# A change to a kernel

A Trainium2 kernel in raw Bass. Each change is traced through the code before it is run; then its result is given, and at the end why.

## The inputs

From the reference program:

~~~python
D_MODEL = 1024
BATCH = 1
SEQ = 256
DEPTH = 2
CHUNK = 64
Q_BLOCK = 128
HEAD_DIM = 64
N_HEADS_TOTAL = D_MODEL // HEAD_DIM
N_HEADS_B = N_HEADS_TOTAL // 4
N_HEADS_A = (N_HEADS_TOTAL - N_HEADS_B) // 2
N_HEADS_C = N_HEADS_TOTAL - N_HEADS_A - N_HEADS_B
DIFF_QK_DIM = HEAD_DIM // 2
DIFF_V_DIM = HEAD_DIM
WIDTH_A = N_HEADS_A * HEAD_DIM
WIDTH_B = N_HEADS_B * DIFF_V_DIM
WIDTH_C = N_HEADS_C * HEAD_DIM
B_QK_WIDTH = N_HEADS_B * 2 * DIFF_QK_DIM
D_MIX = WIDTH_A + WIDTH_B + WIDTH_C
IN_COLS = 3 * WIDTH_A + 2 * B_QK_WIDTH + WIDTH_B + 3 * WIDTH_C
LEFT_CHUNKS = 8
BAND = (LEFT_CHUNKS + 1) * CHUNK
REL_CLIP = 128
D_FF = 2816
NORM_EPS = 1e-6
NEG_INF = -1e30
FFN_RESIDUAL_WEIGHT = 0.5
MEM_LEN = 256
NSA_HEADS = 8
NSA_GROUPS = 2
NSA_HEAD_DIM = 64
CMP_BLOCK = 32
CMP_STRIDE = 16
CMP_HIDDEN = 4 * NSA_HEAD_DIM
SEL_BLOCK = 64
N_SEL = 16
WINDOW = 512
NSA_QBLOCK = 64
FORCE_SCORE = 1e4
GLA_HEADS = 4
GLA_HEAD_DK = 64
GLA_HEAD_DV = 128
GLA_RANK = 16
GLA_TAU = 16.0
def setup_inputs(seed=0):
    out = dict(first_inputs(seed))
    for name, value in second_inputs(seed + 1).items():
        if name != "x":
            out[name + "_2"] = value
    return out
def setup_inputs(seed=0):
    import zlib
    import numpy as np
    out = dict(_drawn_inputs(seed))
    spreads = {}
    factors = {'diff_lambda_q1': 3.687,
     'diff_lambda_k1': 8.0,
     'mem_2': 2.956,
     'ln_mix_2': 8.0,
     'b_merge_2': 8.0,
     'nsa_q_norm_2': 8.0,
     'nsa_k_norm_2': 8.0,
     'cmp_pe_2': 30.772,
     'gla_b_gate_2': 8.0,
     'gla_norm_2': 8.0,
     'mem_norm_2': 8.0,
     'mem_w_kv_2': 2.824,
     'mem_q_norm_2': 8.0,
     'mem_k_norm_2': 8.0,
     'ln_mlp_2': 5.934}
    for name, (base, spread) in spreads.items():
        noise = np.random.default_rng([zlib.crc32(name.encode()), seed]).standard_normal(out[name].shape)
        drawn = base * np.exp(spread * noise) if base else spread * noise
        out[name] = jnp.asarray(drawn.astype(out[name].dtype))
    for name, factor in factors.items():
        out[name] = (out[name] * factor).astype(out[name].dtype)
    return out
~~~

## The kernel

This version passes the check below. Parts that the changes do not touch are left out, as marked.

~~~python
import math
from collections import Counter
from contextlib import ExitStack
from dataclasses import dataclass
from typing import Any
import numpy as np
import concourse.bass as bass
from concourse import mybir
F32 = mybir.dt.float32
F32R = mybir.dt.float32r
I32 = mybir.dt.int32
ALU = mybir.AluOpType
ACT = mybir.ActivationFunctionType
AX = mybir.AxisListType
P = 128
S = 256
MT = S // P
D = 1024
KD = D // P
L = 2
EPS = 1e-6
# ... lines 22 to 29 stand in the diff
COLS1 = 3072
QKV_A, QKV_B, QKV_C = 768 + 1152, 0, 768
OUT_ORDER = (3, 4, 5, 6, 7, 0, 1, 2)
FFN_PIECES = FFN_STRIPS * 6
PIECES1 = 2 * FFN_PIECES + COLS1 // 512 * 4 + KD
MLP_STRIPS = 4096 // 512
N_CMP = 15
PIECES2 = 2 * 4 + 13 * 4 + 12 + KD + MLP_STRIPS * 8
PIECES = L * (PIECES1 + PIECES2)
LEVELS = (128, 64, 32, 16, 8, 4, 2, 1)
SCORE, TURNED, OUT = (4, 5), 6, 7
SEG = ((0, P), (P, S))
BLOCKS = (0, P, 2 * P)
HEAD_COL = {"stick": QKV_C, "band": QKV_A}
NSA_UNITS = 17
Y1_EVENT = {3: 1, 4: 1, 5: 2, 6: 3, 7: 4, 0: 5, 1: 6, 2: 7}
Y2_EVENT = {0: 1, 1: 2, 2: 3, 3: 4, 8: 5, 9: 6, 10: 7, 11: 8, 4: 9, 5: 9, 6: 10, 7: 10}
def mix1_order():
    order, work = [], []
    def between(n=1):
        for _ in range(n):
            if work:
                order.append(work.pop(0))
    diff = [("qk", "diff")] + [("unit", "diff", t) for t in range(10)] + [("diff_norm", i) for i in range(3)]
    stick = [("qk", "stick")] + [("unit", "stick", t) for t in range(8)]
    band = [("qk", "band")] + [("unit", "band", t) for t in range(8)]
    for i in range(COLS1 // 512):
        for j in range(4):
            order.append(("strip", i, j))
            if j < 3:
                between()
        order.append(("take", i))
        work += {0: diff, 3: stick, 5: band}.get(i, [])
        between(min(i, 2))
    made = {3: 1, 4: 1, 5: 2, 6: 3, 7: 4, 0: 5, 1: 6, 2: 7}
    ready = lambda: sum(s in order for s in (("diff_norm", 2),)) + sum(
        ("unit", k, t) in order for k in ("stick", "band") for t in (3, 5, 7))
    for i, kt in enumerate(OUT_ORDER[:-2]):
        while ready() < made[kt]:
            between()
        order.append(("rows", i, kt))
        between()
    between(len(work))
    order.append(("last_rows",))
    return order
STRIPS2 = ("nk", "nq", "z3", "mk", "mq", "mv", "gqk", "gv") + ("merge",) * 6 + ("gr",)
Y2_TILE = {2: 0, 1: 4, 0: 8}
BRANCHES = (2, 0, 1)
ROWS2 = {2: 0, 0: 0, 1: 4}
def mix2_work():
    windows, prep, mem, memory_in, gla, nsa = (
        [(name, i) for i in range(9)] for name in ("windows", "prep", "mem", "memory_in", "gla", "nsa"))
    cmp = [("cmp", k // 4, k % 4) for k in range(8)]
    mu = [("mem_unit", t) for t in range(6)]
    gu = [[("gla_unit", hp, t) for t in range(5)] for hp in range(2)]
    decay = [[("decay", hp, i) for i in range(4)] for hp in range(2)]
    nu = [("nsa_unit", t) for t in range(NSA_UNITS + 2)]
    none = ()
    return {
        "nk": (none, none, none, none),
        "nq": (none, [memory_in[0]], none, [memory_in[1]]),
        "z3": ([prep[0], windows[0]], [memory_in[2]], [prep[1], windows[1]], [prep[2]]),
        "mk": (none, [prep[3]], none, [cmp[0], mem[0]]),
        "mq": ([cmp[1], mem[1]], [cmp[2], mem[2]], [cmp[3], mem[3]], [cmp[4], mem[4]]),
        "mv": ([mem[8], cmp[5], mem[5]], [cmp[6], mem[6]], [cmp[7], ("take_cmp",), mem[7]], [mu[0]]),
        "gqk": ([mu[1], nsa[0]], [mu[2]], [mu[3], nsa[1]], [nsa[6], nsa[2]]),
        "gv": ([mu[4], nsa[3]], [gla[0]], [mu[5], nsa[4]], [gla[1], nsa[5]]),
        ("merge", 0): ([nu[0], gla[2]], [decay[0][0]], [nu[1], decay[0][1]], [decay[0][2]]),
        ("merge", 1): ([nu[2], decay[0][3]], [nu[3]], [gu[0][0]], [nu[4]]),
        ("merge", 2): ([gu[0][1]], [nu[5]], [gu[0][2]], [nu[6]]),
        ("merge", 3): ([gu[0][3]], [nu[7]], [gu[0][4], decay[1][0]], [nu[8], decay[1][1]]),
        ("merge", 4): ([nu[9], decay[1][2]], [nu[10]], [nu[11], decay[1][3]], [nu[12]]),
        ("merge", 5): ([gu[1][0]], [nu[13]], [gu[1][1]], [nu[14]]),
        "gr": ([gu[1][2]], [nu[15]], [gu[1][3]], [nu[16]]),
        ("rows", 2): ([nu[17], gu[1][4]], [nu[18]], [gla[3]], [gla[4]]),
        ("rows", 0): ([gla[5]], [gla[6]], [gla[7]], none),
        ("rows", 1): (none, none),
    }
def mix2_order():
    order, merges, work = [], 0, mix2_work()
    for i, name in enumerate(STRIPS2):
        behind = work[(name, merges) if name == "merge" else name]
        merges += name == "merge"
        for j in range(4):
            order.append(("strip", i, j))
            if j == 3:
                order.append(("take", i))
            order += behind[j]
    for b in BRANCHES:
        for i, steps in enumerate(work["rows", b]):
            order.append(("rows", b, i))
            if b == 2 and i < 3:
                order.append(("gate", BRANCHES[i]))
            if i == 3:
                order += [("branch", b, m) for m in range(MT)]
            order += steps
    order.append(("last_branch",))
    return order
def mix2_pieces():
    steps = [step for step in mix2_order() if step[0] in ("strip", "rows")]
    return {step: i for i, step in enumerate(steps)}
@dataclass
class Memory:
    nc: Any
    T: dict
    raw: Any
    hi: Any
    lo: Any
    x: Any
    h_hi: Any
    h_lo: Any
    y_hi: Any
    y_lo: Any
    big: Any
    memkv: Any
    soft: Any
    qT: Any
    kT: Any
    consts: Any
    special: Any
    extra: Any
    small: Any
    psum: Any
def f32(a):
    return a.bitcast(F32)
def flat(a):
    return a.rearrange("p a b -> p (a b)")
def tiles(a):
    return a.rearrange("p (m c) -> p m c", m=MT)
SEMAPHORES = (
    "hi", "lo", "used",
    "x_in0", "x_in1", "const", "rot", "pre", "par", "mem_in", "masks", "angles", "stored", "w1_0", "w1_1",
    "xt", "xhi", "xlo",
    "ss", "var", "guess", "rstd",
    "silu", "prod", "turned", "yhi", "ylo",
    "f", "fss", "fguess", "x",
    "z0", "z1", "z2", "z3", "z4", "z5",
    "qkt", "qk", "score", "mn", "exp", "prob", "pturn", "pt", "o", "rowtile",
    "lsub", "logw", "w",
    "lamp", "lame", "ob_read", "ob_sq", "ob", "obt", "y1hi", "y1lo",
    "z_nk", "z_mk", "z_mv", "z_nq", "z_mq", "z_gr", "z_z3", "z_gqk", "z_gv", "z_cmp", "z_merge",
    "gains", "mkey", "nsq", "rotated",
    "doubled", "wt", "wsum", "hidden",
    "cpe", "cdve", "cact", "gclip", "gexp",
    "cmin", "cshift", "cexp", "cprob", "cturn", "cpt",
    "glt", "glow", "gate", "gabs", "gsig", "gsum", "diff", "decay", "eb", "gread", "att", "go", "og",
    "gscaled", "gt",
    "y2hi", "y2lo", "sigmoid", "branch", "merged",
    "act", "dve",
)
# ... lines 180 to 190 stand in the diff
        y_hi=sb("y_hi", [P, 12, S], F32R),
        y_lo=sb("y_lo", [P, 12, S], F32R),
        big=sb("big", [P, 12904]),
        memkv=sb("memkv", [P, MT, 1024]),
        soft=sb("soft", [P, 2, 2, 512]),
        qT=sb("qT", [P, 4, S]),
        kT=sb("kT", [P, 4, S]),
        consts=sb("consts", [P, 1024]),
        special=sb("special", [P, 5888]),
        extra=sb("extra", [P, 2048]),
        small=sb("small", [P, 512]),
        psum=stack.enter_context(nc.psum_tensor("psum", [P, 8, 512], F32)),
    )
class Views:
    def __init__(self, M):
        big, special, extra, consts, small = M.big, M.special, M.extra, M.consts, M.small
        at = [0]
        def cell(n):
            at[0] += n
            assert at[0] <= 500, at
            return small[:, at[0] - n:at[0]]
        self.ident = consts[:, 0:128]
        self.tri = consts[:, 128:256]
        self.ones = consts[:, 256:384]
        self.ones2 = consts[:, 256:512]
        self.strict = consts[:, 512:640]
        self.causal = consts[:, 640:896]
        self.cmp_table = consts[:, 896:928].rearrange("p (m n) -> p m n", m=MT)
        self.cmp_valid = consts[:, 928:960].rearrange("p (m n) -> p m n", m=MT)
        self.own_values = consts[:, 960:968]
        self.own_keys = consts[0:32, 968:970]
        self.work_act = tiles(big[:, 0:1024])
        self.work_prod = tiles(big[:, 1024:2048])
        self.work_sq = tiles(big[:, 2048:4096])
        self.work_post = tiles(big[:, 4096:6144])
        self.x_cells = (cell(2), cell(2), cell(2))
        self.scale = self.x_cells[2]
        self.f_cells = (cell(2), cell(2), cell(2), cell(2))
        self.eps = cell(1)
        self.inv_freq = cell(8)
        self.pre1 = special[:, 3328:3376].rearrange("p (l i k) -> p l i k", l=L, i=3)
        self.pre2 = special[:, 5600:5648].rearrange("p (l i k) -> p l i k", l=L, i=3)
        self.pos_i = small[:, 500:503].bitcast(I32)
        self.pos_f = small[:, 504:507]
        self.trig_flat = extra[:, 1872:1920]
        self.trig = self.trig_flat.rearrange("p (f m i) -> p f m i", f=2, m=3)
        self.hid = [extra[:, 512 + 128 * i:640 + 128 * i] for i in range(3)]
        self.stat = [[cell(8) for _ in range(3)] for _ in range(2)]
        self.z1 = tiles(big[:, 0:6144])
        self.post = [big[:, 6144 + 1024 * i:7168 + 1024 * i] for i in range(3)]
        self.band = big[:, 9216:10752].rearrange("p (h k) -> p h k", h=NA)
        self.alibi = special[:, 0:1024].rearrange("p (h k) -> p h k", h=NB)
        self.lam_in = special[:, 1056:1184].rearrange("p (i k) -> p i k", i=4)
        self.lam_c = special[:, 1184:1186]
        self.subln = special[:, 1216:1280]
        self.lam_t = special[:, 1280:1312]
        self.ob = special[:, 1536:2048]
        self.ob2 = special[:, 2048:2560]
        self.lb = [special[:, 2560 + 384 * i:2944 + 384 * i] for i in range(2)]
        self.lams = cell(8)
        self.c_ratio = [cell(2), cell(2)]
        self.r0 = cell(8)
        self.ob_cells = (cell(8), cell(8), cell(8))
        self.masks_flat = special[:, 0:1024]
        self.masks = self.masks_flat.rearrange("p (i q) -> p i q", i=8)
        self.b_merge = special[:, 1024:4096]
        self.gain12 = special[:, 4096:4864]
        self.gla_gain = special[:, 4864:4865]
        self.w2 = special[:, 4992:5248].rearrange("p (k e d) -> p k e d", k=2, e=2)
        self.w_gate = special[0:16, 5248:5504]
        self.pe_rows = special[:, 5504:5536].rearrange("p (k j) -> p k j", k=2)
        self.b_gate = special[:, 5560:5562]
        self.mem_gain = special[:, 5568:5570]
        self.cmp_gain = special[0:32, 5824:5888]
        self.znq = tiles(big[:, 0:2048])
        self.zz = tiles(big[:, 2048:2640])
        self.gqk = tiles(big[:, 2640:3664])
        self.gv = tiles(big[:, 3664:4688])
        self.gr = tiles(big[:, 4688:5712])
        self.mq = tiles(big[:, 5712:6736])
# ... lines 271 to 277 stand in the diff
        self.gla_z, self.gla_sum = (
            a.rearrange("p (a t) -> p a t", a=2) for a in (big[:, 5712:6224], extra[:, 512:1024]))
        self.decays = [big[:, at:at + 1024].rearrange("p (l t) -> p l t", l=4) for at in (4688, 5712)]
        self.gla_prod = big[:, 0:1024]
        self.att = [big[:, 1024 + 128 * i:1152 + 128 * i] for i in range(2)]
        self.att_off = big[:, 1280:1408]
        self.merged = self.merge[:, :, 2 * D:3 * D]
        self.q_buf = M.memkv[:, :, :].rearrange("p m c -> p (m c)").rearrange("p (l t) -> p l t", l=8)
        self.softf = M.soft[:, :, :, :].rearrange("p a b c -> p (a b c)")
        self.mem_sq, self.head_sq = [flat(M.qT), flat(M.kT)], tiles(self.softf[:, 1024:2048])
        self.vb = extra[:, 0:512]
        self.hid_rows = extra[0:32, 0:512]
        self.hid_rep = extra[:, 896:1152].rearrange("p (e c) -> p e c", e=2)
        self.kb = extra[0:32, 1152:1280]
        self.kbd = extra[:, 1280:1312]
        self.pc = extra[:, 1312:1568]
        self.pct = extra[:, 1568:1824]
        self.gates = extra[:, 1824:1872].rearrange("p (m c) -> p m c", m=MT)
        self.glow = self.pct[0:16, :]
        self.kcn = extra[0:32, 1920:1984]
        self.tmp32 = extra[0:32, 1984:2048]
        self.tmp_v = self.hid[1][:, 0:64]
        self.mn16, self.sum16, self.inv16 = cell(16), cell(16), cell(16)
        self.cells24 = (cell(24), cell(24), cell(24))
        self.cells8 = (cell(8), cell(8), cell(8))
        self.m_cells = (cell(2), cell(2), cell(2))
        self.k_cells = (cell(8), cell(8), cell(8))
        self.c_cells = (cell(1), cell(1), cell(1))
        self.dests = {"nk": self.znq[:, :, 512:1024], "nq": self.znq[:, :, 0:512], "mq": self.mq, "z3": self.zz,
                      "gqk": self.gqk, "gv": self.gv, "mk": M.memkv[:, :, 0:512], "mv": M.memkv[:, :, 512:1024]}
    def qk_jobs(self, kind, M):
        if kind == "diff":
            return [(self.z1, QKV_B + 128 * i, M.qT[:, i, :], -32.0 ** -0.5) for i in range(2)] + [
                (self.z1, QKV_B + 256 + 128 * i, M.kT[:, i, :], 1.0) for i in range(2)]
        if kind in HEAD_COL:
            col, scale = HEAD_COL[kind], -0.125 if kind == "band" else 0.125
            return [(self.z1, col + 128 * i, M.qT[:, i, :], scale) for i in range(3)] + [
                (self.z1, col + 384 + 128 * i, M.kT[:, i, :], 1.0) for i in range(3)]
        if kind == "mem_q":
            return [(self.mq, P * h, M.qT[:, h, :], self.mem_gain[:, 0:1]) for h in range(4)]
        if kind == "mem_k":
            return [(M.memkv, P * h, M.kT[:, h, :], self.mem_gain[:, 1:2]) for h in range(4)]
        if kind == "gla":
            return [(self.gqk, P * i, self.gla_q[i], 0.125) for i in range(2)] + [
                (self.gqk, 256 + P * i, self.gla_k[i], 1.0) for i in range(2)]
        return [(self.znq, 512, M.kT[:, 0, :], 1.0), (self.znq, 640, M.kT[:, 1, :], 1.0)] + [
            (self.znq, P * j, M.qT[:, j, :], -0.125) for j in range(4)]
def sp_program(M, V, sem, landed):
    sp, T = M.nc.sync, M.T
    n = Counter()
    def piece():
        c = n["piece"]
# ... lines 330 to 336 stand in the diff
            piece()
        sp.dma_start(target, source).then_inc(sem[name], 16)
    def first_mixer(layer):
        if layer:
            sp.wait_ge(sem["x"], 12 * layer)
        for i in range(3):
            load(V.post[i], T["post1"][layer, i].partition_broadcast(P))
        load(M.special[:, 0:1024], T["special1"])
        load(V.lam_in, T["lams"][layer].partition_broadcast(P))
        load(V.lam_c, T["lam_const"][layer].partition_broadcast(P))
        load(V.subln, T["subln"][layer].partition_broadcast(P))
        load(V.band, T["band"][layer])
    def second_mixer(layer):
        if layer == 0:
            sp.wait_ge(sem["xlo"], 8 * 3 * L)
            load(V.masks_flat, T["masks"], "masks")
        else:
            sp.wait_ge(sem["x"], 4 * (3 * L + 2 * layer - 1))
        for target, name in ((V.w2, "w2"), (V.w_gate, "w_gate"), (V.pe_rows, "pe"), (V.b_gate, "b_gate")):
            load(target, T[name][layer])
        load(V.gla_gain, T["gla_gain"][layer].rearrange("(p o) -> p o", o=1))
        load(V.mem_gain, T["mem_gain"][layer])
        for target, name in ((V.b_merge, "b_merge"), (V.gain12, "gain12")):
            load(target, T[name][layer].partition_broadcast(P))
        load(V.cmp_gain, T["cmp_gain"][layer].partition_broadcast(32))
        load(M.memkv[:, :, :], T["mem"].rearrange("b (m p) d -> p (b m) d", p=P), "mem_in")
    for layer in range(L):
        for _ in range(8):
            piece()
        first_mixer(layer)
        while n["piece"] < layer * PIECES1 + PIECES1 - FFN_PIECES + 8:
            piece()
        if layer == L - 1:
            second_mixer(0)
        while n["piece"] < (layer + 1) * PIECES1:
            piece()
    for layer in range(L):
# ... lines 374 to 379 stand in the diff
        while n["piece"] < L * PIECES1 + (layer + 1) * PIECES2 - 8 * MLP_STRIPS + 8:
            piece()
        if layer + 1 < L:
            second_mixer(layer + 1)
        while n["piece"] < L * PIECES1 + (layer + 1) * PIECES2:
            piece()
def in_mixer(c):
    block, at = divmod(c, PIECES1) if c < L * PIECES1 else divmod(c - L * PIECES1, PIECES2)
    if c < L * PIECES1:
        return FFN_PIECES - 4 <= at < PIECES1 - FFN_PIECES + 4 or at >= PIECES1 - 4
    return at < PIECES2 - 8 * MLP_STRIPS + 4 or at >= PIECES2 - 4
def pool_program(M, sem):
    pool = M.nc.gpsimd
    for c in range(PIECES):
        slot = c % RING
        pool.wait_ge(sem["hi"], c + 1)
        parts = 4 if in_mixer(c) else 1
        for i in range(parts):
            w = slice(i * PIECE // parts, (i + 1) * PIECE // parts)
            t = pool.tensor_tensor(M.lo[:, slot, w], M.raw[:, slot, w], f32(M.hi[:, slot, w]), ALU.subtract)
        t.then_inc(sem["lo"], 1)
def pe_program(M, V, sem):
    pe, psum, hi, lo = M.nc.tensor, M.psum, M.hi, M.lo
    h_hi, h_lo, y_hi, y_lo, soft, qT, kT = M.h_hi, M.h_lo, M.y_hi, M.y_lo, M.soft, M.qT, M.kT
    n = Counter()
    free = {0: None, 1: None, "turned": None, "out": None}
    def nxt(name, k=1):
        n[name] += k
        return n[name]
    def wait_free(bank):
        if free[bank]:
            pe.wait_ge(sem[free[bank][0]], free[bank][1])
    def product(out, lhs_hi, lhs_lo, rhs_hi, rhs_lo, start, stop):
        pe.matmul(out, lhs_hi, rhs_hi, start=start, stop=False)
        pe.matmul(out, lhs_hi, rhs_lo, start=False, stop=False)
        return pe.matmul(out, lhs_lo, rhs_hi, start=False, stop=stop)
    def strip_piece(c, j, a_hi, a_lo, bank, feats=None):
        pe.wait_ge(sem["lo"], c + 1)
        slot = c % RING
        if feats is not None:
            pe.wait_ge(sem["xlo"], 8 * feats + 4 + j + 1)
        for i in range(2):
            k = 2 * j + i
            for m in range(MT):
                w = slice(i * 512, i * 512 + 512)
                t = product(psum[:, bank + m, :], a_hi[:, k, m * P:m * P + P], a_lo[:, k, m * P:m * P + P],
                            hi[:, slot, w], lo[:, slot, w], k == 0, k == KD - 1)
        t.then_inc(sem["used"], 1)
    def rows_tile(c, m, kt, a_hi, a_lo, bank, start, stop):
        slot = c % RING
        for i in range(2):
            w = slice(i * 512, i * 512 + 512)
            t = product(psum[:, bank + 2 * m + i, :], a_hi[:, kt, m * P:m * P + P], a_lo[:, kt, m * P:m * P + P],
                        hi[:, slot, w], lo[:, slot, w], start, stop)
        return t
    def rows(c, kt, a_hi, a_lo, bank, start, stop=False):
        pe.wait_ge(sem["lo"], c + 1)
        for m in range(MT):
            t = rows_tile(c, m, kt, a_hi, a_lo, bank, start, stop)
        t.then_inc(sem["used"], 1)
    def last_rows(c, kt, n_kt, a_hi, a_lo, bank):
        for m in range(MT):
            for i in range(n_kt):
                if m == 0:
                    pe.wait_ge(sem["lo"], c + i + 1)
                t = rows_tile(c + i, m, kt + i, a_hi, a_lo, bank, False, i == n_kt - 1)
                if m:
                    t.then_inc(sem["used"], 1)
            if m == 0:
                t.then_inc(sem["f"], 1)
    def turned_tile(src, m, pairs, banks, ready, until):
        f = n["feats"]
        for pair in pairs:
            if ready == "x_in":
                pe.wait_ge(sem[f"x_in{m}"], 16)
            elif ready and pair % 2 == 0:
                pe.wait_ge(sem[ready], until + 2 * m + pair // 2 + 1)
            if m:
                pe.wait_ge(sem["xlo"], 8 * f + pair + 1)
            for i in range(2):
# ... lines 460 to 462 left out
    def enter(src, banks, ready, until, c, tile_piece, pair_of):
        f = n["feats"]
        turned_tile(src, 0, range(4), banks, ready, until)
        for m in range(MT):
            for j in range(4):
                pe.wait_ge(sem["lo"], c + j + 1)
                pe.wait_ge(sem["xlo"], 8 * f + 4 * m + pair_of(j) + 1)
                t = tile_piece(c + j, m, j)
                if m:
                    t.then_inc(sem["used"], 1)
# ... lines 473 to 475 left out
    def strip_tile(c, m, j):
        slot = c % RING
        for i in range(2):
            k, w = 2 * j + i, slice(i * 512, i * 512 + 512)
            t = product(psum[:, m, :], h_hi[:, k, m * P:m * P + P], h_lo[:, k, m * P:m * P + P],
                        hi[:, slot, w], lo[:, slot, w], k == 0, k == KD - 1)
# ... lines 482 to 660 left out
    def mix2(layer, c0):
# ... lines 662 to 832 left out
        for step in mix2_order():
# ... lines 834 to 849 left out
            elif what == "cmp":
                kv, j = step[1:]
                if j == 0:
                    pe.wait_ge(sem["wsum"], 2 * layer + kv + 1)
                    pe.wait_ge(sem[f"w1_{kv}"], 64 * layer + 64)
                if kv == 0 and j == 0:
                    wait_free("out")
                for jj in range(4):
                    k = 4 * j + jj
                    t = pe.matmul(psum[0:32, OUT, kv * 256:kv * 256 + 256], V.windows[kv][:, 32 * k:32 * k + 32],
                                  V.w1[kv][j][:, jj * 256:jj * 256 + 256], start=k == 0, stop=k == 15)
                if kv and j == 3:
# ... lines 862 to 864 left out
            elif what == "windows":
                kv = step[1]
                pe.wait_ge(sem["doubled"], layer + 1)
                pe.wait_ge(sem["xlo"], 8 * n["feats"])
                wait_free(kv)
                for g in range(2):
                    for m in range(MT):
                        col = ((m * 2 + kv) * 2 + g) * 128
                        t = pe.transpose(psum[:, SCORE[kv], g * S + m * P:g * S + m * P + P],
                                         V.doubled[:, col:col + 128], V.ident)
                t.then_inc(sem["wt"], 1)
                free[kv] = ("wsum", nxt("wsum"))
# ... lines 877 to 941 left out
    for layer in range(L):
# ... lines 943 to 948 left out
    for layer in range(L):
# ... lines 950 to 954 left out
def act_program(M, V, sem, landed):
    act, psum, T = M.nc.scalar, M.psum, M.T
# ... lines 957 to 969 left out
    def round_piece(c):
# ... lines 971 to 973 left out
        slot = c % RING
        act.wait_ge(landed[slot], 16 * (c // RING + 1))
        if c >= RING:
            act.wait_ge(sem["used"], c - RING + 1)
        act.activation(M.hi[:, slot, :], M.raw[:, slot, :], ACT.Copy).then_inc(sem["hi"], 1)
# ... lines 979 to 1021 left out
    def last_rows(c, n_kt, bank, norm):
        round_piece(c + AHEAD)
# ... lines 1024 to 1027 left out
        for i in range(1, n_kt):
            round_piece(c + i + AHEAD)
        if norm:
            row_squares(bank, 1, ("used", c + n_kt))
        def between():
            if norm:
                row_guess(1)
            round_piece(c + n_kt + AHEAD)
        return between
    def feed_forward(c, strips, gated, n0, rstd, once=None):
# ... lines 1038 to 1040 left out
        def project(c, s):
            bank = 2 if s == n0 + 1 else 0
            for j in range(4):
                round_piece(c + j + AHEAD)
            act.wait_ge(sem["used"], c + 4)
# ... lines 1046 to 1053 left out
        def turn(c, s):
# ... lines 1055 to 1057 left out
            act.wait_ge(sem["used"], c)
# ... lines 1059 to 1064 left out
        for s in range(n0 + 2, n0 + strips):
            project(c, s)
            turn(c, s - 1)
            for i in range(kts):
                round_piece(c + 4 + i + AHEAD)
# ... lines 1070 to 1073 left out
        for i in range(kts):
            round_piece(c + i + AHEAD)
# ... lines 1076 to 1093 left out
        act.activation(out, src, ACT.Copy, scale=scale).then_inc(sem[name], 1)
# ... lines 1095 to 1098 left out
    def mix1(layer, c0, rstd):
# ... lines 1100 to 1108 left out
        for step in mix1_order():
            what = step[0]
            if what == "strip":
                round_piece(c0 + 4 * step[1] + step[2] + AHEAD)
# ... lines 1113 to 1115 left out
            elif what == "take" and step[1] % 2:
                i = step[1]
                act.wait_ge(sem["used"], c0 + 4 * i + 4)
# ... lines 1119 to 1150 left out
            elif what == "rows":
                round_piece(c0 + 24 + step[1] + AHEAD)
# ... lines 1153 to 1155 left out
    def mix2(layer, c0, rstd):
# ... lines 1157 to 1204 left out
        for step in mix2_order():
            what = step[0]
            if what == "strip":
                round_piece(piece[step] + AHEAD)
# ... lines 1209 to 1218 left out
            elif what == "take":
                i = step[1]
                name = names[i]
                if name in ("mk", "nq", "mq", "gqk"):
                    act.wait_ge(sem["used"], piece["strip", i, 3] + 1)
                    act.wait_ge(sem["rstd"], m_rstd if name == "mk" else rstd)
                    take(V.dests[name], 2 * (i % 2), V.m_cells[2] if name == "mk" else V.scale, "z_" + name)
                elif name == "gr":
                    act.wait_ge(sem["used"], piece["strip", i, 3] + 1)
# ... lines 1228 to 1233 left out
            elif what == "prep" and step[1] == 0:
                act.wait_ge(sem["z_nq"], layer + 1)
                act.wait_ge(sem["z_nk"], layer + 1)
# ... lines 1237 to 1284 left out
            elif what == "rows":
                round_piece(piece[step] + AHEAD)
# ... lines 1287 to 1296 left out
            elif what == "last_branch":
# ... lines 1298 to 1300 left out
                for i in range(KD - 2):
                    round_piece(c + i + AHEAD)
# ... lines 1303 to 1309 left out
    for m in range(MT):
        load(M.x[:, m, :], T["x"].rearrange("b (m p) d -> p (b m) d", p=P)[:, m, :], f"x_in{m}")
    load(M.consts[:, :], T["consts"], "const")
    load(V.pre1, T["pre1"].rearrange("l p i k -> p l i k"), "pre")
    load(V.pre2, T["pre2"].rearrange("l p i k -> p l i k"), "pre")
    for c in range(AHEAD):
# ... lines 1316 to 1318 left out
    c, rest = 0, lambda: round_piece(AHEAD)
    for layer in range(L):
        rstd = x_features(V.pre1[:, layer, 0, :], (2, 3, 4, 5), rest)
        if layer == 0:
            act.wait_ge(sem["dve"], 1)
            for m in range(MT):
                load(V.pos_i[:, m:m + 1],
                     T["positions"].rearrange("b (p o) -> p (b o)", o=1)[m * P:m * P + P, :], "rot")
            ends = T["positions"].rearrange("b (n t) -> (b n) t", t=16)
            for g in range(2):
                load(V.pos_i[16 * g:16 * g + 15, 2:3], ends[1:16, 15:16], "rot", allow_slow_non_contiguous=True)
            load(V.inv_freq, T["consts"][:, 976:984], "rot")
# ... lines 1331 to 1335 left out
    for layer in range(L):
# ... lines 1337 to 1341 left out
    rows_out = T["out"].rearrange("b (m p) d -> p (b m) d", p=P)
# ... lines 1343 to 1346 left out
def dve_program(M, V, sem):
# ... lines 1348 to 1423 left out
    def feed_forward(c, strips, gated, n0, rstd, gain, once=None):
# ... lines 1425 to 1457 left out
        return c, lambda: add_plain(4, 1, ("used", c))
# ... lines 1459 to 1488 left out
    def mix1(layer, c0, rstd):
# ... lines 1490 to 1565 left out
        for step in mix1_order():
            what = step[0]
            if what == "take" and step[1] % 2 == 0:
                i = step[1]
                dve.wait_ge(sem["used"], c0 + 4 * i + 4)
# ... lines 1571 to 1601 left out
    def mix2(layer, c0, rstd):
# ... lines 1603 to 1608 left out
        def windows(i):
            kv = i
            rows_ = V.windows[kv]
# ... lines 1612 to 1614 left out
            for g in range(2):
                ps4 = psum[:, SCORE[kv], g * S:g * S + S].rearrange("p (n j r) -> p r j n", j=8, r=2)
                for par in range(2):
                    for half in range(2):
                        pr = slice(64 * par, 64 * par + 64)
                        t = dve.tensor_tensor(
                            whole[pr, 8 * half:8 * half + 8, g, 0:15], ps4[pr, par, :, half:half + 15],
                            V.pe_rows[pr, kv, 8 * half:8 * half + 8].unsqueeze(2).broadcast_to((64, 8, 15)), ALU.add)
# ... lines 1623 to 1864 left out
        for step in mix2_order():
# ... lines 1866 to 1872 left out
            elif what == "take":
                i = step[1]
                name = names[i]
                if name in ("nk", "mv", "z3", "gv"):
                    dve.wait_ge(sem["used"], piece["strip", i, 3] + 1)
# ... lines 1878 to 1888 left out
                elif name == "merge":
                    cols = slice(512 * merges, 512 * merges + 512)
                    merges += 1
                    dve.wait_ge(sem["used"], piece["strip", i, 3] + 1)
# ... lines 1893 to 1920 left out
            elif what == "branch":
                b, m = step[1:]
                dve.wait_ge(sem["used"], piece["rows", b, 3] + 1)
                branch(b, m)
            elif what == "last_branch":
# ... lines 1926 to 1928 left out
                def second_tile():
                    dve.wait_ge(sem["used"], c)
# ... lines 1931 to 1933 left out
        return c + KD, lambda: add_plain(4, 1, ("used", c + KD))
# ... lines 1935 to 1988 left out
    for layer in range(L):
# ... lines 1990 to 1997 left out
    for layer in range(L):
# ... lines 1999 to 2005 left out
def build(nc, T):
    with ExitStack() as stack:
        M = memory(nc, T, stack)
        V = Views(M)
        sem = {name: stack.enter_context(nc.semaphore("s_" + name)) for name in SEMAPHORES}
        landed = [stack.enter_context(nc.semaphore(f"s_landed{i}")) for i in range(RING)]
# ... lines 2012 to 2016 left out
def pieces_of(w, cols):
    K, N = w.shape
    per = PIECE // cols
    a = w.reshape(K // P // per, per, P, N // cols, cols)
    return a.transpose(3, 0, 2, 1, 4).reshape(-1, P, PIECE)
def ffn_pieces(up, down, strips, rows_per):
    u = up.reshape(strips, 4, P, PIECE)
    d = down.reshape(strips, rows_per, P, PIECE)
# ... lines 2025 to 2095 left out
def kernel(**inputs):
# ... lines 2097 to 2125 left out
    T, feed = {}, {}
    for name, v in arrays.items():
        feed[f"in_{name}"] = np.ascontiguousarray(v)
        T[name] = nc.dram_tensor(f"in_{name}", v.shape, mybir.dt.from_np(v.dtype), kind="ExternalInput").ap()
    T["out"] = nc.dram_tensor("out", (1, S, D), F32, kind="ExternalOutput").ap()
    build(nc, T)
    return run_bass_kernel_spmd(nc, [feed], core_ids=[0]).results[0]["out"]
~~~

## The check

Each version is built for the chip and then run in the instruction-level simulator with its race detector on. The run must end, and the outputs must be finite and agree with the reference within bounds. A version can fail by a data race, a semaphore race, a deadlock, NaN or inf, wrong values, a read of memory that it has not written, or a refusal by the build. The simulator fills memory that was never written with NaN and refuses most reads of bytes that still belong to an earlier tile.

## Change 1, to the kernel above

~~~diff
--- before.py
+++ after.py
@@ -22,8 +22,8 @@
 BIG = 1e30
 HUGE = 3e38
 PIECE = 1024
-RING = 4
-AHEAD = 3
+RING = 6
+AHEAD = 5
 D_FF = 2816
 FFN_STRIPS = D_FF // 256
 NA, NB = 6, 4
@@ -180,11 +180,12 @@
 def memory(nc, T, stack):
     def sb(name, shape, dtype=F32):
         return stack.enter_context(nc.sbuf_tensor(name, list(shape), dtype))
+    with nc.sbuf_tensor("raw", [P, RING, PIECE], F32) as raw:
+        pass
+    lo = sb("lo", [P, RING, PIECE], F32R)
     return Memory(
-        nc=nc, T=T,
-        raw=sb("raw", [P, RING, PIECE]),
+        nc=nc, T=T, raw=raw, lo=lo,
         hi=sb("hi", [P, RING, PIECE], F32R),
-        lo=sb("lo", [P, RING, PIECE], F32R),
         x=sb("x", [P, MT, D]),
         h_hi=sb("h_hi", [P, KD, S], F32R),
         h_lo=sb("h_lo", [P, KD, S], F32R),
@@ -271,7 +272,7 @@
         self.merge = tiles(big[:, 6736:12880])
         self.windows = [big[:, 6736 + 512 * kv:7248 + 512 * kv] for kv in range(2)]
         self.w1 = [[a[:, at:at + 1024] for a, at in places] for places in (
-            ((big, 2640), (big, 3664), (big, 4688), (extra, 0)), ((big, 7760), (big, 8784), (big, 10832), (big, 11856)))]
+            ((big, 4688), (extra, 0), (big, 7760), (big, 8784)), ((big, 2640), (big, 3664), (big, 10832), (big, 11856)))]
         self.doubled = big[:, 9808:10832]
         self.gla_q = [big[:, 1408 + 256 * i:1664 + 256 * i] for i in range(2)]
         self.gla_k = [M.kT[:, 2 + i, :] for i in range(2)]
@@ -330,7 +331,7 @@
         n["piece"] += 1
         slot = c % RING
         if c >= RING:
-            sp.wait_ge(sem["lo"], c - RING + 1)
+            sp.wait_ge(sem["used"], c - RING + 1)
         sp.dma_start(M.raw[:, slot, :], T["stream"][c]).then_inc(landed[slot], 16)
     def load(target, source, name="par"):
         for _ in range(3):
@@ -374,6 +375,8 @@
         while n["piece"] < L * PIECES1 + layer * PIECES2 + 8:
             piece()
         for kv in range(2):
+            if kv:
+                sp.wait_ge(sem["z_nk"], layer + 1)
             for i, target in enumerate(V.w1[kv]):
                 piece()
                 sp.dma_start(target, T["w1"][layer, kv, i]).then_inc(sem[f"w1_{kv}"], 16)
~~~

### Trace

1. The hunks, in order.
- `RING = 6`, `AHEAD = 5`: slot count, rounding distance and number of `landed` semaphores.
- `memory`: `raw` is allocated in a `with` that closes at once. `lo` is allocated next, then `hi`; `raw` and `lo` have one shape and element size.
- `V.w1`: kv 0 goes to big 4688, extra 0, big 7760, big 8784. Kv 1 goes to big 2640, 3664, 10832, 11856.
- `piece()`: SP waits on `used` instead of `lo`.
- W1 loop: before kv 1, SP waits for `z_nk >= layer + 1`.

2. Space. Before, three rings took 3 * 4 * 4096 = 49152 bytes per partition. Now two live rings take 2 * 6 * 4096 = 49152. If the closed allocation is handed out again, the total does not grow. The context manager deallocates on exit, and `lo` is the next request, of the same 24576 bytes. The allocator body is not printed; the design reads as a deliberate alias of `raw` and `lo`.

3. Is the alias sound within one piece? ACT reads `raw[slot]`, writes `hi` and increments `hi`. Pool waits `hi >= c + 1`, then runs `tensor_tensor(M.lo[:, slot, w], M.raw[:, slot, w], f32(M.hi...), subtract)`. Input and output are the same 4-byte elements at the same index, so each element is read before its own write. The four parts of a mixer piece are disjoint columns, and core k serves only its own 16 partitions, so no core needs another's bytes. All operands are SBUF, legal for GpSimd. ACT's read precedes Pool's write through `hi`. No other printed reader of `raw` exists.

4. Is the refill sound? DMA of piece c waits `used >= c - 5`. For c = 6 that is 1: piece 0 was consumed. For c = 100 it is 95: piece 94, slot 4, and 100 % 6 = 4. PE attaches `used` to the last matmul of a piece; in `last_rows` and `enter` only the m = 1 pass increments, which is the last reader. The Trainium skill's TensorE page states that matmuls complete in program order, so the count covers all reads. PE had waited on `lo`, Pool on `hi`, so all three older accesses are ordered. The old wait on `lo` would have let the DMA overwrite live `lo` data; the new one closes that.

5. `landed[slot]` is waited for at `16 * (c // 6 + 1)`. Only one DMA per slot is in flight, since the next needs `used`, which follows ACT's wait. No partial counts can mix.

6. Does ACT stall in a cycle? `round_piece(c + 5)` waits `used >= c + 5 - 6 + 1 = c`. The old form gave c + 3 - 4 + 1 = c, the same threshold. In `enter`, PE needs c..c+3 before the first `used`; rounding c+4 needs only `used >= c - 1`. Startup rounds 0..4, which need no `used`, and `rest` rounds 5. SP's piece 6 needs `used >= 1`, reachable with 0..5. The end guard in `round_piece` is left out.

7. SP waits between pieces. `first_mixer(1)` waits `x >= 12` with pieces base..base+7 issued; before that point ACT rounds at most base+5. `second_mixer(0)` waits `xlo >= 48`, the features of the last FFN, again with 8 of its pieces out. `second_mixer(1)` waits `x >= 28` with 8 MLP pieces out, and ACT needs at most 5 ahead plus one. None waits on a piece behind it. Each `load` issues three pieces first: 11 loads end at F+40 of 66 FFN pieces, 10 loads at M+37 of 64. All remain ahead of their users.

8. Can the new `z_nk` wait lock? SP stands there with base+11 issued. The nk take is a DVE step needing `used >= base + 4` and presumably the row scale. ACT's strip steps 0 to 3 round base+5..base+8, all issued. Work behind nk is `none` throughout. The value agrees with ACT's own `z_nk`, `layer + 1` wait in `prep`. Kv 1 is needed at `cmp` 4, after the mq strip, piece base+19; its last DMA follows piece base+15, needing `used >= base + 10`. Reachable.

9. Did the weaker SP pace expose kv 0 targets? Old: piece k waited `lo >= k - 3`, whose rounding implied `used >= k - 7`. Big 4688 was at k = 10, giving base+3; now k = 8 gives `used >= base + 3`. Extra 0: old k = 11, base+4; now k = 9, base+4. Big 7760: 12 gives base+5, now 10 gives base+5. Big 8784: 13 gives base+6, now 11 gives base+6. The same PE thresholds hold.

10. What still lives there? `work_post` covers 4096:6144. `used >= base + 3` means strip piece 2 ran, after `xlo` of tile 1 pair 2, which needs the second half of x; the final add was done. `post[2]` at 8192:9216 is read by that same add. One thing is lost: the old wait also implied ACT had rounded base+6, past its x squares. Those presumably go to `work_sq`, 2048:4096, which kv 0 no longer touches. Kv 1's 2640 and 3664 do touch it, and there `z_nk` follows the row scale and hence the squares. The bodies of `x_features` are left out.

11. Longer lifetime of 2640:4688: now held until `cmp` 5, in mv j = 0. The views there are `gqk` and `gv`. Their takes wait `used` of later strips, which PE runs after `cmp` 7, so the order holds. `gr` at 4688 and `merge` from 6736 are taken later still. `windows` ends at 7760 and `doubled` spans 9808:10832, exactly between 8784 + 1024 and 10832: no overlap. `hid_rows` in extra 0 belongs to work after `take_cmp`. PE reads `V.w1[kv][j]` by index, so the new places hold the right weights, 64 counts per kv per layer.

12. Weighing. No printed line gives a race or cycle. The riskiest access is the DMA into `raw` over live `lo`, closed by `sp.wait_ge(sem["used"], c - RING + 1)`; next is the kv 1 load over `work_sq`, closed by the `z_nk` wait. Remaining doubt is the unseen scratch use and the allocator's treatment of the closed tensor. The forecast is that the version passes.

Verdict before the run: it passes the check (chance of passing: 85 in 100).

### Result

The version passed the check.

## Why change 1 passed

A near version failed with a data race:

~~~text
RaceCondition: Single-core race (core 0)
WRITE(big) without proper synchronization with prior op WRITE(big) which is Activation instruction #819, but this WRITE is only synchronized with Activation instructions through #816. The current op is SDMA packets on HWDGE queue of SP (qSPDynamicHW) engines 0,1,2,3,4,5,6,7,8,9,10,11,12,13,14,15 (#364 on engine 0).
Prior Instruction I-16209 : ACT Activation wait:S[s_x]>=24 out=[dt.float32@big_set+3072:[[12904, 128], [1, 1024]], dt.float32@small_set+1:[[512, 128], [1, 1]]] in=[dt.float32@x_set+1024:[[2048, 128], [1, 1024]], 0, 1, 0] func=ActivationFunctionType.Square  update:S[s_ss]++1
[cut]
~~~

From that version to this one:

~~~diff
--- before.py
+++ after.py
@@ -273,5 +273,5 @@
         self.windows = [big[:, 6736 + 512 * kv:7248 + 512 * kv] for kv in range(2)]
         self.w1 = [[a[:, at:at + 1024] for a, at in places] for places in (
-            ((big, 2640), (big, 3664), (big, 4688), (extra, 0)), ((big, 7760), (big, 8784), (big, 10832), (big, 11856)))]
+            ((big, 4688), (extra, 0), (big, 7760), (big, 8784)), ((big, 2640), (big, 3664), (big, 10832), (big, 11856)))]
         self.doubled = big[:, 9808:10832]
         self.gla_q = [big[:, 1408 + 256 * i:1664 + 256 * i] for i in range(2)]
@@ -376,4 +376,6 @@
             piece()
         for kv in range(2):
+            if kv:
+                sp.wait_ge(sem["z_nk"], layer + 1)
             for i, target in enumerate(V.w1[kv]):
                 piece()
~~~

The riskiest place is the kv 1 load of w1 into `(big, 2640), (big, 3664)`. Those targets overlap `work_sq`, big 2048:4096, where ACT leaves its squares of x.

With four slots, the load behind piece base+8 stood behind `sp.wait_ge(sem["lo"], c - RING + 1)`, so `lo >= base+5`. That needs base+4 rounded, which ACT does in mix2's second strip step, after its squares.

With six slots and a wait on `used`, the same place gives only `used >= base+3`. PE reaches that with pieces that ACT rounded earlier.

The near version's message shows the gap. An SP DMA writes `big` while ACT's `Square` into 3072:4096 is ordered only through #816, not #819. The range meets both 2640:3664 and 3664:4688. The printed part of the message gives no output range for the DMA; the load into 2640:3664 is likely, because it is issued first, behind the weaker wait.

This version moves both targets to kv 1, behind `sp.wait_ge(sem["z_nk"], layer + 1)`. The nk values are presumably scaled by `rstd`, which comes from those squares; the body is left out. Kv 0 gets 4688, extra 0, 7760 and 8784 instead, outside `work_sq`.

The deciding rule is in the code and the message: a load issued by one engine into scratch that another engine writes needs a wait, or an all-engine barrier, that follows that engine's last access to the scratch.

On a chip. No chip run of this version is shown, and a pass in the simulator leaves that open.

The trace in hindsight. The forecast was right. Step 10 decided it: it saw that the old wait "also implied ACT had rounded base+6", that the squares go to 2048:4096, and that `z_nk` covers kv 1. The near version's message confirms the place of the squares, which was a guess there. Steps 2, 8, 10 and 11 rested partly on left-out lines or the allocator. The pass settles, for the simulator, that the closed `raw` allocation builds, that the in-place subtraction agrees with the reference, and that the `z_nk` wait does not lock.

To carry over. When a ring's refill wait moves to another semaphore, list what the old wait also ordered for other DMAs on that queue, above all loads into scratch that a compute engine still writes.
